# A change to a kernel

A Trainium2 kernel in raw Bass. Each change is traced through the code before it is run; then its result is given, and at the end why.

## The inputs

From the reference program:

~~~python
D_MODEL = 1024
BATCH = 1
SEQ = 512
DEPTH = 1
N_HEADS = 8
QK_NOPE_DIM = 64
QK_ROPE_DIM = 32
QK_HEAD_DIM = QK_NOPE_DIM + QK_ROPE_DIM
V_HEAD_DIM = 64
Q_LORA_RANK = 384
KV_LORA_RANK = 256
ROPE_THETA = 10000.0
Q_BLOCK = 128
SSM_WIDTH = 512
SSM_GROUP = 16
SSM_GROUPS = SSM_WIDTH // SSM_GROUP
SSM_STATE = 64
DT_MIN = 0.001
DT_MAX = 0.1
N_BRANCHES = 2
D_FF = 2816
CONV_WIDTH = 3
EPS = 1e-6
OFF_CQ = 0
OFF_CKV = OFF_CQ + Q_LORA_RANK
OFF_KR = OFF_CKV + KV_LORA_RANK
OFF_U = OFF_KR + QK_ROPE_DIM
OFF_GATE = OFF_U + SSM_WIDTH
D_IN = OFF_GATE + N_BRANCHES * D_MODEL
kernel_name = "hybrid_mla_s5_gated_convffn"
~~~

The reference program's inputs, by name, type and shape:

~~~text
x: float32 [1, 512, 1024]
positions: int32 [1, 512]
mix_norm_pre: float32 [1, 1024]
w_in: float32 [1, 1024, 3232]
q_norm: float32 [1, 384]
w_uq: float32 [1, 384, 768]
kv_norm: float32 [1, 256]
w_uk: float32 [1, 256, 512]
w_uv: float32 [1, 256, 512]
ssm_lambda_re: float32 [1, 32, 64]
ssm_lambda_im: float32 [1, 32, 64]
ssm_log_dt: float32 [1, 32]
ssm_b_re: float32 [1, 32, 64, 16]
ssm_b_im: float32 [1, 32, 64, 16]
ssm_c_re: float32 [1, 32, 16, 64]
ssm_c_im: float32 [1, 32, 16, 64]
ssm_d: float32 [1, 32, 16]
w_glu: float32 [1, 512, 512]
b_glu: float32 [1, 512]
w_branch_attn: float32 [1, 512, 1024]
w_branch_ssm: float32 [1, 512, 1024]
b_gate: float32 [1, 2048]
w_out: float32 [1, 1024, 1024]
mix_norm_post: float32 [1, 1024]
ffn_norm_pre: float32 [1, 1024]
w_up: float32 [1, 1024, 5632]
conv_w: float32 [1, 3, 5632]
conv_b: float32 [1, 5632]
w_down: float32 [1, 2816, 1024]
ffn_norm_post: float32 [1, 1024]
~~~

## The kernel

This version passes the check below. Parts that the changes do not touch are left out, as marked.

~~~python
from contextlib import ExitStack
import math
import numpy as np
import concourse.bass as bass
from concourse import mybir
from concourse.alu_op_type import AluOpType as ALU
ACT = mybir.ActivationFunctionType
F32 = mybir.dt.float32
F32R = mybir.dt.float32r
I32 = mybir.dt.int32
AX_X = mybir.AxisListType.X
P = 128
D = 1024
L = 512
NH = 8
NOPE = 64
ROPE = 32
QK = NOPE + ROPE
VD = 64
# ... lines 20 to 22 left out
GROUPS = 32
GH = 16
NS = 64
FF = 2816
EPS = 1e-6
TT = L // P
KD = D // P
KQ = RQ // P
# ... lines 31 to 33 left out
NU = WS // P
HG = NH // 2
CH = 512
RING = 4
HALF = 2 * GH
PAIRS = GROUPS // 2
SUB = 4
NC = L // SUB
# ... lines 42 to 47 stand in the diff
EXP_TAYLOR = [1 / math.factorial(n) for n in range(8)]
MASKED = -3.0e38
GATES_FIRST = 3
GATES_SSM = (3, 2, 2, 1)
# ... lines 52 to 54 left out
V_BANK = (0, 1, 3, 4)
# ... lines 56 to 103 left out
V_QN, V_KVN = 0, KQ
V_BG = V_KVN + KKV
# ... lines 106 to 121 stand in the diff
    with ctx:
        def at(name, offset, shape, dt=F32):
            return nc.alloc_sbuf_tensor_at(name, shape, dt, offset=BASE + offset)
        raw = at("raw", 0, [P, RING, CH])
        w_hi = at("w_hi", 8 * KB, [P, RING, CH], F32R)
        w_lo = at("w_lo", 16 * KB, [P, RING, CH], F32R)
# ... lines 128 to 139 stand in the diff
        hb_glu = at("hb_glu", 62 * KB + 192, [P, NU])
        R = 62 * KB + 256
        def reg(name, kb, shape, dt=F32):
            return at(name, R + int(kb * KB), shape, dt)
        x_sq = reg("x_sq", 0, [P, 2, D])
# ... lines 145 to 150 stand in the diff
        kr_f = reg("kr_f", 139, [P, L])
        cos_t = reg("cos_t", 141, [P, L])
# ... lines 153 to 158 left out
        ang = reg("ang", 87, [P, L])
# ... lines 160 to 163 left out
        rot_c = reg("rot_c", 36, [P, PAIRS, NC])
        rot_s = reg("rot_s", 44, [P, PAIRS, NC])
        ab = reg("ab", 52, [P, SUB, 2, PAIRS, GH])
        ca = reg("ca", 60, [P, SUB + 1, 2, PAIRS, GH])
# ... lines 168 to 176 left out
        m_t = reg("m_t", 103, [P, 2, L])
        s_hi = reg("s_hi", 107, [P, 2, PPT, NC], F32R)
# ... lines 179 to 186 stand in the diff
        q_hi, q_lo, k_hi, k_lo = q_hl[:, 0], q_hl[:, 1], k_hl[:, 0], k_hl[:, 1]
        v_hi = reg("v_hi", 60, [P, TT, L], F32R)
        v_lo = reg("v_lo", 68, [P, TT, L], F32R)
        pT_hi = reg("pT_hi", 76, [P, TT, L], F32R)
        pT_lo = reg("pT_lo", 84, [P, TT, L], F32R)
        qr_hl = reg("qr_hl", 76, [P, 2, L], F32R)
        prob = reg("prob", 92, [P, 2, L])
        at_f = reg("at_f", 96, [P, NU, L])
# ... lines 195 to 217 left out
        ps = ctx.enter_context(nc.psum_tensor("ps", [P, 8, L], F32))
        def sem(name):
            return ctx.enter_context(nc.semaphore(name))
        x_landed = [sem(f"x_landed{t}") for t in range(TT)]
        raw_landed = [sem(f"raw_landed{s}") for s in range(RING)]
        (g_landed, vec_landed, pos_landed, small_landed, bc_landed, x1_landed, gmid_landed,
# ... lines 224 to 230 stand in the diff
        x_transposed, xT_rounded, xT_split = sem("x_transposed"), sem("xT_rounded"), sem("xT_split")
        x1_ready = sem("x1_ready")
        c_copied, c_squared, c_sums, c_totals = sem("c_copied"), sem("c_squared"), sem("c_sums"), sem("c_totals")
        c_ms, c_rms, cn_ready, cn_rounded, cn_split = (
            sem("c_ms"), sem("c_rms"), sem("cn_ready"), sem("cn_rounded"), sem("cn_split"))
        angle_ready, sine_ready = sem("angle_ready"), sem("sine_ready")
        kr_ready, kr_rounded, kr_split = sem("kr_ready"), sem("kr_rounded"), sem("kr_split")
        gate_done = sem("gate_done")
        v_rounded, v_split = sem("v_rounded"), sem("v_split")
        q_rounded, q_split, k_rounded, k_split = sem("q_rounded"), sem("q_split"), sem("k_rounded"), sem("k_split")
        qr_ready, qr_rounded, qr_split = sem("qr_ready"), sem("qr_rounded"), sem("qr_split")
        scores_done, max_ready, exp_done, probs_ready = sem("scores_done"), sem("max_ready"), sem("exp_done"), sem("probs_ready")
        probs_transposed, pT_rounded, pT_split = sem("probs_transposed"), sem("pT_rounded"), sem("pT_split")
        at_copied = sem("at_copied")
        heads_done, at_rounded, at_split = sem("heads_done"), sem("at_rounded"), sem("at_split")
# ... lines 246 to 251 stand in the diff
            sem("bu_done"), sem("states_ready"), sem("states_rounded"), sem("states_split"))
        y_summed, y_done, y_rounded, y_split = sem("y_summed"), sem("y_done"), sem("y_rounded"), sem("y_split")
        glu_tanh, glu_ready, ss_rounded, ss_split = sem("glu_tanh"), sem("glu_ready"), sem("ss_rounded"), sem("ss_split")
        mg_ready, mg_rounded, mg_split = sem("mg_ready"), sem("mg_rounded"), sem("mg_split")
        tokens_summed = sem("tokens_summed")
# ... lines 257 to 264 left out
        def sm(name):
            return small[:, SI[name], :]
# ... lines 267 to 313 left out
        def _(pe):
            def three(o, wh, wl, xh, xl, start, stop):
                pe.matmul(o, wh, xh, start=start, stop=False, skip_group_check=True)
                pe.matmul(o, wh, xl, start=False, stop=False, skip_group_check=True)
                return pe.matmul(o, wl, xh, start=False, stop=stop, skip_group_check=True)
# ... lines 319 to 357 left out
            def gate_tiles(n):
                for _ in range(n):
                    gate_half(gate[0], 0)
                    gate_half(gate[0], 1)
                    gate[0] += 1
# ... lines 363 to 370 left out
            def system(it):
                pe.wait_ge(blocks_ready, 8 * (it + 1))
                if it == 0:
                    pe.wait_ge(kr_ready, 1)
                    pe.wait_ge(c_ms, 2)
                    pe.wait_ge(u_split, NU)
                else:
                    pe.wait_ge(ba_split, it)
                    pe.wait_ge(ca_split, it)
                for c in range(2):
                    for q in range(PPT):
                        last = pe.transpose(ps[:, c, q * P:(q + 1) * P],
                                            ba_blk[:, c, q, :, :].rearrange("p s h -> p (s h)"), ident[:, :])
                last.then_inc(ba_transposed, 1)
                for q in range(PPT):
                    for c in range(2):
                        last = pe.matmul(ps[0:HALF, 2, q * P:(q + 1) * P], ba_blk[:, c, q, SUB - 1, :],
                                         ca_blk[:, c, q, 0:SUB, :].rearrange("p s h -> p (s h)"),
                                         start=(c == 0), stop=(c == 1), skip_group_check=True)
                last.then_inc(kn_done, 1)
            def state_inputs(it):
# ... lines 392 to 394 left out
                for c in range(2):
                    for q in range(PPT):
                        last = three(ps[:, 3 + c, q * NC:(q + 1) * NC], ba_hi[:, c, q, :], ba_lo[:, c, q, :],
                                     u_hi[:, it, q, :], u_lo[:, it, q, :], True, True)
                last.then_inc(bu_done, 1)
            def outputs(it):
# ... lines 401 to 404 left out
                for q in range(PPT):
# ... lines 406 to 408 left out
                    for c in range(2):
                        last = three(o, ca_hi[:, c, q, :, :].rearrange("p s h -> p (s h)"),
                                     ca_lo[:, c, q, :, :].rearrange("p s h -> p (s h)"),
                                     s_hi[:, c, q, :], s_lo[:, c, q, :], False, c == 1)
                last.then_inc(y_summed, 1)
            system(0)
            gate_tiles(GATES_FIRST - 2)
            for it in range(NU):
                state_inputs(it)
                if it:
                    outputs(it - 1)
                if it + 1 < NU:
                    gate_tiles(1)
                    system(it + 1)
                    gate_tiles(GATES_SSM[it] - 1)
                else:
                    gate_tiles(GATES_SSM[it])
            pe.wait_ge(cn_split, KQ + KKV)
            pe.wait_ge(ca_split, NU)
            pe.wait_ge(inputs_read, NU)
            for kk in range(KKV):
# ... lines 430 to 432 left out
                for t in range(TT):
                    tok = slice(t * P, (t + 1) * P)
                    last = three(ps[:, V_BANK[t], :], cn_hi[:, KQ + kk, tok], cn_lo[:, KQ + kk, tok],
# ... lines 436 to 438 left out
            UNITS = HG * TT
            for g in range(2):
# ... lines 441 to 454 left out
                for m, bank in enumerate((3, 0)):
                    for k in range(KKV):
                        cols = slice((2 * m + k) * P, (2 * m + k + 1) * P)
                        last = three(ps[:, bank, :], w_hi[:, s, cols], w_lo[:, s, cols],
                                     cn_hi[:, KQ + k, :], cn_lo[:, KQ + k, :], k == 0, k == KKV - 1)
                last.then_inc(chunks_multiplied, 1)
                pe.wait_ge(q_split, HG * (g + 1))
# ... lines 462 to 467 stand in the diff
                        pe.wait_ge(exp_done, UNITS * g + u - 1)
# ... lines 469 to 475 stand in the diff
                    pe.wait_ge(probs_ready, UNITS * g + u + 1)
                    for j in range(u % TT + 1):
                        last = pe.transpose(ps[:, 2 + u % 2, j * P:(j + 1) * P],
                                            prob[:, u % 2, j * P:(j + 1) * P], ident[:, :])
                    last.then_inc(probs_transposed, 1)
                def values(h):
                    head = HG * g + h
                    pe.wait_ge(pT_split, UNITS * g + TT * (h + 1))
                    if head >= 2:
                        pe.wait_ge(at_copied, 2 * (head // 2))
                    pair = slice((head // 2) * P, (head // 2 + 1) * P)
                    for j in range(TT):
                        last = three(ps[:, 4 + h % 2, j * P:L], v_hi[:, j, pair], v_lo[:, j, pair],
                                     pT_hi[:, j, j * P:L], pT_lo[:, j, j * P:L], j == 0, j == TT - 1)
                    last.then_inc(heads_done, 1)
                half, halves = 0, 2 * GATES_ATTN[g]
# ... lines 492 to 501 stand in the diff
                gate[0] += GATES_ATTN[g]
            pe.wait_ge(y_split, NU)
# ... lines 504 to 605 left out
        def _(act):
            act.dma_start(small[:, 0:3, :], ssm_small).then_inc(small_landed, 16)
            for t in range(TT):
                act.dma_start(x_in[:, t, :], x_t[t, :, :]).then_inc(x_landed[t], 16)
                if t == 0:
# ... lines 611 to 616 stand in the diff
                act.activation(squares, src, ACT.Square, accum_out=st(0, n)).then_inc(sq_summed, 1)
            def root(n):
                act.wait_ge(ms_ready, n + 1)
                act.activation(st(2, n), st(1, n), ACT.Sqrt).then_inc(rms_ready, 1)
            def round_xT(n):
                t = n % TT
                act.wait_ge(x_transposed, n + 1)
                for b in range(2):
# ... lines 625 to 632 stand in the diff
                    act.wait_ge(sq_summed, t - 1)
                square_sum(PRE + t, x_sq[:, t % 2, :], x_in[:, t, :])
                root(PRE + t)
# ... lines 636 to 641 stand in the diff
            act.activation(cos_t[:, :], ang[:, :], ACT.Sin).then_inc(sine_ready, 1)
            act.wait_ge(angle_ready, 4)
            act.activation(sm("cs"), sm("r"), ACT.Sin).then_inc(sine_ready, 1)
# ... lines 645 to 656 left out
            def gate_tanh(n):
                act.wait_ge(chunks_multiplied, END[("gate", n)])
                act.activation(gates[:, n, :], ps[:, 6 + n % 2, :], ACT.Tanh, bias=hb_gate[:, n:n + 1],
                               scale=0.5).then_inc(gate_done, 1)
# ... lines 661 to 665 left out
            def blocks(it):
                pr = slice(it * PPT, (it + 1) * PPT)
# ... lines 668 to 672 left out
                for c in range(2):
                    for e in range(2):
                        rows, cols = slice(NS * e, NS * (e + 1)), slice(GH * e, GH * (e + 1))
                        act.activation(ba_blk[rows, c, :, :, cols], ab[rows, :, c, pr, :].rearrange("p s q h -> p q s h"),
# ... lines 677 to 682 stand in the diff
                    act.wait_ge(bu_done, it)
                for c in range(2):
                    act.activation(ba_hi[:, c, :, :], ps[:, c, :].rearrange("p (q n) -> p q n", q=PPT),
                                   ACT.Copy).then_inc(ba_rounded, 1)
# ... lines 687 to 709 left out
            gate_tanhs(1)
# ... lines 711 to 716 stand in the diff
            for it in range(NU):
# ... lines 718 to 725 left out
                if it == 0:
                    for j in range(KQ + KKV):
                        act.wait_ge(cn_ready, j + 1)
# ... lines 729 to 734 stand in the diff
            activate(NU - 1)
            for e, col in enumerate((V_EVEN, V_ODD)):
                act.activation(kr_hl[:, 0, e, :], kr_f[:, :], ACT.Copy, scale=vec[:, col:col + 1]).then_inc(kr_rounded, 1)
            UNITS = HG * TT
            scale = 1.0 / math.sqrt(QK)
            for g in range(2):
# ... lines 741 to 754 left out
                for m, bank in enumerate((4, 5)):
                    act.wait_ge(chunks_multiplied, END[("uq", 3 * g + m)])
                    for e in range(2):
                        act.activation(q_hi[0:NOPE, 2 * m + e, :], ps[e * NOPE:(e + 1) * NOPE, bank, :],
                                       ACT.Copy, scale=scale).then_inc(q_rounded, 1)
                act.wait_ge(chunks_multiplied, END[("uk", g)])
                for m, bank in enumerate((3, 0)):
                    for e in range(2):
                        act.activation(k_hi[0:NOPE, 2 * m + e, :], ps[e * NOPE:(e + 1) * NOPE, bank, :],
                                       ACT.Copy).then_inc(k_rounded, 1)
                def copy_pair(pair):
                    act.wait_ge(heads_done, HG * g + 2 * pair + 2)
                    for e in range(2):
                        act.activation(at_f[e * VD:(e + 1) * VD, 2 * g + pair, :], ps[e * VD:(e + 1) * VD, 4 + e, :],
                                       ACT.Copy).then_inc(at_copied, 1)
                half = 0
                for t in range(UNITS + 3):
                    if t == 12:
                        copy_pair(0)
                    if t < UNITS:
                        n = (t % TT + 1) * P
                        act.wait_ge(max_ready, UNITS * g + t + 1)
                        if t >= 2:
                            act.wait_ge(probs_transposed, UNITS * g + t - 1)
                        act.activation(prob[:, t % 2, 0:n], ps[:, t % 2, 0:n], ACT.Exp, bias=rowst[:, 0, t % 4:t % 4 + 1],
                                       accum_out=rowst[:, 1, t % 4:t % 4 + 1]).then_inc(exp_done, 1)
                    if 2 <= t < UNITS + 2:
                        u = t - 2
                        i = u % TT
                        act.wait_ge(probs_transposed, UNITS * g + u + 1)
                        if u >= TT or g:
                            act.wait_ge(heads_done, HG * g + u // TT)
                        act.activation(pT_hi[:, 0:i + 1, i * P:(i + 1) * P],
                                       ps[:, 2 + u % 2, 0:(i + 1) * P].rearrange("p (j n) -> p j n", n=P),
                                       ACT.Copy).then_inc(pT_rounded, 1)
                    if g and t in Y_STEPS:
                        j = Y_STEPS.index(t)
                        act.activation(y_hi[:, j, :], y_f[j][:, :], ACT.Copy).then_inc(y_rounded, 1)
                    if t - 1 in GATE_STEPS[g]:
                        half += 1
                        if half % 2 == 0:
                            gate_tanhs(1)
                copy_pair(1)
            act.wait_ge(at_copied, NH)
            for j in range(NU):
                act.activation(at_hi[:, j, :], at_f[:, j, :], ACT.Copy).then_inc(at_rounded, 1)
            for m in range(NU):
# ... lines 802 to 804 left out
                act.activation(glu_t[:, m % 2, :], ps[:, m, :], ACT.Tanh, bias=hb_glu[:, m:m + 1],
                               scale=0.5).then_inc(glu_tanh, 1)
# ... lines 807 to 865 left out
        def _(dve):
            steps = [0]
            def link(ins):
                ins.then_inc(dve_step, 1)
                steps[0] += 1
                dve.wait_ge(dve_step, steps[0])
            def tt(o, a, b, op):
                link(dve.tensor_tensor(o, a, b, op))
            def ts(o, a, s1, s2, op0, op1):
                link(dve.tensor_scalar(o, a, s1, s2, op0, op1))
            def stt(o, a, s, b, op0, op1):
                link(dve.scalar_tensor_tensor(out=o, in0=a, scalar=s, in1=b, op0=op0, op1=op1))
# ... lines 878 to 901 left out
            def exponential(o, y):
                n, r, p = sm("n"), sm("r"), sm("p")
                ts(sm("y"), y, -90.0, 89.0, ALU.max, ALU.min)
                ts(n, sm("y"), 1.0 / math.log(2), ROUND, ALU.mult, ALU.add)
                ts(n, n, ROUND, None, ALU.subtract, ALU.bypass)
                stt(r, n, -LN2[0], sm("y"), ALU.mult, ALU.add)
                stt(r, n, -LN2[1], r, ALU.mult, ALU.add)
                ts(p, r, EXP_TAYLOR[7], None, ALU.mult, ALU.bypass)
                for c in EXP_TAYLOR[6:0:-1]:
                    stt(p, p, c, r, ALU.add, ALU.mult)
                ts(p, p, 1.0, None, ALU.add, ALU.bypass)
                ts(n, n, -127.0, 128.0, ALU.max, ALU.min)
                ts(n, n, 127.0, None, ALU.add, ALU.bypass)
# ... lines 915 to 934 stand in the diff
                if t == 0:
# ... lines 936 to 940 left out
                if t:
# ... lines 942 to 948 stand in the diff
            clamp(ang[:, :], 2)
            dve.wait_ge(sine_ready, 2)
            quarter_turn(ang[:, :], ang_k[:, :])
            clamp(ang[:, :], 3)
            dve.wait_ge(sine_ready, 3)
# ... lines 954 to 993 stand in the diff
                    for q in range(PPT):
                        o = (slice(HALF * s, HALF * (s + 1)), j, q, slice(None))
                        ins = dve.tensor_tensor(u_lo[o], ps[HALF * q:HALF * (q + 1), j, s::SUB], u_hi[o].bitcast(F32), ALU.subtract)
# ... lines 997 to 1023 stand in the diff
            dve.wait_ge(compacts_ready, 1)
            link(dve.tensor_copy(kn_hi[:, :, :, :].rearrange("p q s h -> p (q s h)"), m_t[:, 0, :]))
            link(dve.tensor_copy(kn_lo[:, :, :, :].rearrange("p q s h -> p (q s h)"), m_t[:, 0, :]))
# ... lines 1027 to 1046 left out
            def split_inputs(it):
                for c in range(2):
                    dve.wait_ge(ba_rounded, 2 * it + c + 1)
                    ins = dve.tensor_tensor(ba_lo[:, c, :, :], ps[:, c, :].rearrange("p (q n) -> p q n", q=PPT),
                                            ba_hi[:, c, :, :].bitcast(F32), ALU.subtract)
                    if c:
                        ins.then_inc(ba_split, 1)
            def own_kernel():
                return ps[0:HALF, 2, :].rearrange("p (q t h) -> p q t h", q=PPT, t=SUB)
            def add_skip(it):
                eye = ident[0:HALF, 0:HALF].unsqueeze(1).to_broadcast([HALF, PPT, HALF])
                dd = d_skip[:, it * PPT:(it + 1) * PPT].unsqueeze(2).to_broadcast([HALF, PPT, HALF])
                dt_ = m_t[0:HALF, 0, 0:PPT * HALF].rearrange("p (q h) -> p q h", q=PPT)
                tt(dt_, eye, dd, ALU.mult)
                dve.wait_ge(kn_done, it + 1)
                own = own_kernel()
                dve.tensor_tensor(own[:, :, 0, :], own[:, :, 0, :], dt_, ALU.add).then_inc(skip_added, 1)
            def split_outputs(it):
# ... lines 1065 to 1069 left out
                for s in range(SUB):
                    o = (slice(HALF * s, HALF * (s + 1)), slice(None), slice(s, SUB), slice(None))
# ... lines 1072 to 1088 stand in the diff
                pr = slice(it * PPT, (it + 1) * PPT)
                link(dve.tensor_copy(decay[:, :, :], sm("m4")[:, pr].unsqueeze(2).to_broadcast([P, PPT, NC])))
# ... lines 1091 to 1096 stand in the diff
                tt(zr, br, rc, ALU.mult)
                tt(mr, bi, rs, ALU.mult)
                tt(zr, zr, mr, ALU.add)
# ... lines 1100 to 1111 left out
                dve.tensor_tensor(zi, zi, dec, ALU.add).then_inc(states_ready, 1)
                if it + 1 < NU:
                    split_inputs(it + 1)
                    add_skip(it + 1)
                dve.wait_ge(states_ready, it + 1)
# ... lines 1117 to 1122 stand in the diff
                    for j in range(KQ + KKV):
                        dve.scalar_tensor_tensor(out=c_raw[:, j, :], in0=c_raw[:, j, :], scalar=vec[:, V_QN + j:V_QN + j + 1],
# ... lines 1125 to 1135 left out
            UNITS = HG * TT
            scale = 1.0 / math.sqrt(QK)
            for g in range(2):
# ... lines 1139 to 1149 left out
                for m, bank in enumerate((3, 0)):
                    for e in range(2):
                        dve.wait_ge(k_rounded, HG * g + 2 * m + e + 1)
                        o = (slice(0, NOPE), 2 * m + e, slice(None))
                        dve.tensor_tensor(k_lo[o], ps[e * NOPE:(e + 1) * NOPE, bank, :], k_hi[o].bitcast(F32),
                                          ALU.subtract).then_inc(k_split, 1)
                for t in range(UNITS + 3):
                    if t < UNITS:
# ... lines 1158 to 1165 stand in the diff
                        u = t - 1
                        n = (u % TT + 1) * P
                        dve.wait_ge(exp_done, UNITS * g + u + 1)
# ... lines 1169 to 1284 left out
def _lay_out_stream(w):
    stream = np.zeros((NCHUNK, P, CH), np.float32)
    cols = _columns()
    tiles = CH // P
    for n, (name, part) in enumerate(ORDER):
        kind, j = name
        if name in cols:
            mat, c = cols[name]
            block = w[mat][part * CH:(part + 1) * CH][:, c]
            k = block.shape[0] // P
            stream[n, :, :k * P] = block.reshape(k, P, P).transpose(1, 0, 2).reshape(P, k * P)
        elif kind == "uk":
            block = w["w_uk"][:, j * HG * NOPE:(j + 1) * HG * NOPE]
            stream[n] = block.reshape(KKV, P, tiles // KKV, P).transpose(1, 2, 0, 3).reshape(P, CH)
        elif kind == "uv":
            stream[n] = w["w_uv"][part * P:(part + 1) * P]
        else:
            mat = w[{"w_out": "w_out", "down": "w_down"}[kind]]
            stream[n] = mat[j * P:(j + 1) * P, part * CH:(part + 1) * CH]
    return stream
def kernel(**inputs):
# ... lines 1306 to 1310 left out
    def tiles(v):
        return v.reshape(-1, P).T
# ... lines 1313 to 1319 stand in the diff
    norms = np.concatenate([a["mix_norm_pre"], a["mix_norm_post"], a["ffn_norm_pre"], a["ffn_norm_post"]], axis=0)
    def states(v):
        v = v.reshape(PAIRS, 2, NS, *v.shape[2:])
        return np.moveaxis(v, 0, 2).reshape(P, PAIRS, *v.shape[3:])
    ldt = np.broadcast_to(a["ssm_log_dt"][0][:, None], (GROUPS, NS))
    ssm_small = np.stack([states(a["ssm_lambda_re"][0]), states(a["ssm_lambda_im"][0]), states(ldt)], axis=1)
    ssm_bc = np.stack([states(a["ssm_b_re"][0]), states(a["ssm_b_im"][0]),
# ... lines 1327 to 1333 stand in the diff
    out = nc.dram_tensor("out_0_dram", _OUT, F32, kind="ExternalOutput").ap()
    build(nc, *args, out.rearrange("a l d -> (a l) d"))
    result = run(nc, [arrays], core_ids=[0])
    return result.results[0]["out_0_dram"]
~~~

## The check

Each version is built for the chip and then run in the instruction-level simulator with its race detector on. The run must end, and the outputs must be finite and agree with the reference within bounds. A version can fail by a data race, a semaphore race, a deadlock, NaN or inf, wrong values, a read of memory that it has not written, or a refusal by the build. The simulator fills memory that was never written with NaN and refuses most reads of bytes that still belong to an earlier tile.

## Change 1, to the kernel above

~~~diff
--- before.py
+++ after.py
@@ -42,6 +42,8 @@
 PPT = 4
 O_CQ, O_CKV, O_KR, O_U, O_GATE = 0, RQ, RQ + RKV, RQ + RKV + ROPE, RQ + RKV + ROPE + WS
 ROUND = 12582912.0
+TURN_UNIT = 65536.0
+TURN_IN = 0.4999999
 TWO_PI = (6.28125, 0.001934051513671875, 2 * math.pi - 6.28125 - 0.001934051513671875)
 PI_IN = 3.1415925
 LN2 = (0.693359375, math.log(2) - 0.693359375)
@@ -106,16 +108,16 @@
 V_BGLU = V_BG + NG
 V_INV = V_BGLU + NU
 V_EVEN, V_ODD, V_SIGN = V_INV + 1, V_INV + 2, V_INV + 3
-V_CONV = V_SIGN + 1
+V_QUARTER = V_SIGN + 1
+V_CONV = V_QUARTER + 1
 NV = V_CONV + 4 * 2 * NF
 S_NAMES = ["lr", "li", "ldt", "dt", "y", "n", "r", "p", "mag", "ang", "k", "sn", "cs", "ar", "ai",
            "den", "nr", "t0", "t1", "t2", "zr", "zi", "m4"]
-S_NAMES += [f"a{k}{c}" for k in (2, 3, 4) for c in "ri"]
-S_NAMES += [f"w{k}{c}" for k in (1, 2, 4, 8, 16, 32, 64, 128, 256) for c in "ri"]
+S_NAMES += ["t3", "turn", "turn_hi", "turn_lo"]
 SI = {n: i for i, n in enumerate(S_NAMES)}
 KB = 1024
 BASE = 16512
-def build(nc, w_stream, x, positions, vecs, norms, ssm_small, ssm_bc, ssm_d, out):
+def build(nc, w_stream, x, positions, vecs, steps_row, norms, ssm_small, ssm_bc, ssm_d, out):
     x_t = x.rearrange("(t p) d -> t p d", p=P)
     out_t = out.rearrange("(t p) d -> t p d", p=P)
     ctx = ExitStack()
@@ -128,12 +130,15 @@
         xT_hi = at("xT_hi", 24 * KB, [P, KD, L], F32R)
         xT_lo = at("xT_lo", 40 * KB, [P, KD, L], F32R)
         ident = at("ident", 56 * KB, [P, P])
-        causal = at("causal", 56 * KB + 512, [P, P])
+        causal_r = at("causal_r", 56 * KB + 512, [P, P], F32R)
         ones = at("ones", 57 * KB, [P, P])
         vec = at("vec", 57 * KB + 512, [P, NV])
         stat = at("stat", 58 * KB + 576, [P, 4, 4 * TT])
         rowst = at("rowst", 58 * KB + 832, [P, 4, 4])
         small = at("small", 58 * KB + 896, [P, len(S_NAMES), PAIRS])
+        pw = at("pw", 60 * KB + 512, [P, 2, SUB, PAIRS])
+        za = at("za", 61 * KB, [P, 2, SUB, PAIRS])
+        ident_r = at("ident_r", 61 * KB + 512, [P, P], F32R)
         k_int = at("k_int", 62 * KB, [P, PAIRS], I32)
         d_skip = at("d_skip", 62 * KB + 64, [HALF, PAIRS])
         hb_gate = at("hb_gate", 62 * KB + 128, [P, NG])
@@ -145,6 +150,8 @@
         x_in = reg("x_in", 20, [P, TT, D])
         xn = reg("xn", 36, [P, 2, D])
         g_mix_pre = reg("g_mix_pre", 44, [P, D])
+        causal = reg("causal", 48, [P, P])
+        turn_steps = reg("turn_steps", 145, [P, NC])
         gates = reg("gates", 113, [P, NG, L])
         c_raw = reg("c_raw", 121, [P, KQ + KKV, L])
         r_bc = reg("r_bc", 131, [P, 2, L])
@@ -179,8 +186,7 @@
         s_lo = reg("s_lo", 135, [P, 2, PPT, NC], F32R)
         decay = reg("decay", 111, [P, PPT, NC])
         bc_in = reg("bc_in", 103, [P, 4, PAIRS, GH])
-        bt = reg("bt", 107, [P, 2, PAIRS, GH])
-        rt = reg("rt", 0, [P, 2, PAIRS * NC // 2])
+        bt = reg("bt", 0, [P, 2, SUB, PAIRS, GH])
         y_f = [reg(f"y_f{i}", 20 + 2 * i, [P, L]) for i in range(NU)]
         q_hl = reg("q_hl", 28, [P, 2, HG, L], F32R)
         k_hl = reg("k_hl", 44, [P, 2, HG, L], F32R)
@@ -224,7 +230,7 @@
          gpost_landed, krope_landed, qrope_landed, out_written) = [sem(n) for n in (
              "g_landed", "vec_landed", "pos_landed", "small_landed", "bc_landed", "x1_landed",
              "gmid_landed", "gpost_landed", "krope_landed", "qrope_landed", "out_written")]
-        consts_ready = sem("consts_ready")
+        consts_ready, masks_rounded = sem("consts_ready"), sem("masks_rounded")
         weights_hi, weights_split, chunks_multiplied = sem("weights_hi"), sem("weights_split"), sem("chunks_multiplied")
         dve_step = sem("dve_step")
         sq_summed, ms_ready, rms_ready, xn_ready = sem("sq_summed"), sem("ms_ready"), sem("rms_ready"), sem("xn_ready")
@@ -246,6 +252,7 @@
         u_rounded, u_split = sem("u_rounded"), sem("u_split")
         compacts_ready, blocks_ready, ba_transposed, kn_done = (
             sem("compacts_ready"), sem("blocks_ready"), sem("ba_transposed"), sem("kn_done"))
+        turns_ready, rotations_ready = sem("turns_ready"), sem("rotations_ready")
         skip_added, ba_rounded, ba_split = sem("skip_added"), sem("ba_rounded"), sem("ba_split")
         ca_rounded, ca_split, inputs_read = sem("ca_rounded"), sem("ca_split"), sem("inputs_read")
         bu_done, states_ready, states_rounded, states_split = (
@@ -462,6 +469,7 @@
                 pe.wait_ge(k_split, HG * (g + 1))
                 pe.wait_ge(krope_landed, 16 * KROPE_DMAS)
                 pe.wait_ge(qrope_landed, 16 * QROPE_DMAS * (g + 1))
+                pe.wait_ge(masks_rounded, 2)
                 def scores(u):
                     h, i = u // TT, u % TT
                     if u >= 2:
@@ -469,7 +477,9 @@
                     tok = slice(i * P, (i + 1) * P)
                     n = (i + 1) * P
                     three(ps[:, u % 2, 0:n], q_hi[:, h, tok], q_lo[:, h, tok],
-                          k_hi[:, h, 0:n], k_lo[:, h, 0:n], True, True).then_inc(scores_done, 1)
+                          k_hi[:, h, 0:n], k_lo[:, h, 0:n], True, False)
+                    pe.matmul(ps[:, u % 2, i * P:n], ident_r[:, :], causal_r[:, :], start=False, stop=True,
+                              skip_group_check=True).then_inc(scores_done, 1)
                 def turn_probs(u):
                     if u >= 2 or g:
                         pe.wait_ge(pT_split, UNITS * g + u - 1)
@@ -492,10 +502,10 @@
                 for t in range(UNITS + 3):
                     if t >= 6 and (t - 6) % TT == 0:
                         values((t - 6) // TT)
+                    if t < UNITS:
+                        scores(t)
                     if 2 <= t < UNITS + 2:
                         turn_probs(t - 2)
-                    if t < UNITS:
-                        scores(t)
                     if half < halves and t in GATE_STEPS[g]:
                         gate_half(gate[0] + half // 2, half % 2)
                         half += 1
@@ -611,6 +621,7 @@
                     act.dma_start(g_mix_pre[:, :], norms[0:1, :].partition_broadcast(P).rearrange("p a d -> p (a d)")).then_inc(g_landed, 16)
             act.dma_start(pos_i[:, :], positions.partition_broadcast(P).rearrange("p a d -> p (a d)")).then_inc(pos_landed, 16)
             act.dma_start(vec[:, :], vecs).then_inc(vec_landed, 16)
+            act.dma_start(turn_steps[:, :], steps_row.partition_broadcast(P).rearrange("p a d -> p (a d)")).then_inc(vec_landed, 16)
             act.dma_start(bc_in[:, :, :, :], ssm_bc).then_inc(bc_landed, 16)
             act.dma_start(d_skip[:, :], ssm_d).then_inc(bc_landed, 16)
             def square_sum(n, squares, src):
@@ -625,8 +636,6 @@
                     act.activation(xT_hi[:, 4 * b:4 * b + 4, t * P:(t + 1) * P],
                                    ps[:, 2 * t + b, :].rearrange("p (k n) -> p k n", k=4),
                                    ACT.Copy).then_inc(xT_rounded, 1)
-            act.wait_ge(angle_ready, 1)
-            act.activation(sm("sn"), sm("r"), ACT.Sin).then_inc(sine_ready, 1)
             for t in range(TT):
                 act.wait_ge(x_landed[t], 16)
                 if t >= 2:
@@ -636,6 +645,8 @@
                 if t >= 1:
                     round_xT(t - 1)
             round_xT(TT - 1)
+            act.wait_ge(angle_ready, 1)
+            act.activation(sm("sn"), sm("r"), ACT.Sin).then_inc(sine_ready, 1)
             act.wait_ge(angle_ready, 2)
             act.activation(sin_t[:, :], ang[:, :], ACT.Sin).then_inc(sine_ready, 1)
             act.wait_ge(angle_ready, 3)
@@ -677,6 +688,12 @@
                                        ACT.Copy).then_inc(blocks_ready, 1)
                         act.activation(ca_blk[rows, c, :, :, cols], ca[rows, :, c, pr, :].rearrange("p s q h -> p q s h"),
                                        ACT.Copy).then_inc(blocks_ready, 1)
+            def rotations(it):
+                pr = slice(it * PPT, (it + 1) * PPT)
+                act.wait_ge(turns_ready, it + 1)
+                act.activation(rot_c[:, pr, :], rot_c[:, pr, :], ACT.Sin, bias=vec[:, V_QUARTER:V_QUARTER + 1],
+                               scale=-2 * math.pi)
+                act.activation(rot_s[:, pr, :], rot_s[:, pr, :], ACT.Sin, scale=2 * math.pi).then_inc(rotations_ready, 1)
             def round_inputs(it):
                 act.wait_ge(ba_transposed, it + 1)
                 if it:
@@ -711,6 +728,7 @@
             act.wait_ge(c_ms, 2)
             act.activation(r_bc[:, :, :], r_bc[:, :, :], ACT.Sqrt).then_inc(c_rms, 1)
             gate_tanhs(1)
+            rotations(0)
             round_inputs(0)
             round_outputs(0)
             gate_tanhs(GATES_FIRST - 2)
@@ -729,6 +747,8 @@
                         act.activation(cn_hi[:, j, :], c_raw[:, j, :], ACT.Copy).then_inc(cn_rounded, 1)
                     act.wait_ge(cn_split, KQ + KKV)
                 gate_tanhs(GATES_SSM[it] - int(it + 1 < NU))
+                if it + 1 < NU:
+                    rotations(it + 1)
             act.wait_ge(chunks_multiplied, END[("uv", 0)])
             for t in range(TT):
                 act.activation(v_hi[:, t, :], ps[:, V_BANK[t], :], ACT.Copy).then_inc(v_rounded, 1)
@@ -915,20 +935,24 @@
                 link(dve.tensor_copy(k_int[:, :], n))
                 ts(k_int[:, :], k_int[:, :], 23, None, ALU.logical_shift_left, ALU.bypass)
                 tt(o, p, k_int[:, :].bitcast(F32), ALU.mult)
-            def cmul(outs, a, b, t0, t1):
-                tt(t0, a[0], b[0], ALU.mult)
-                tt(t1, a[1], b[1], ALU.mult)
-                tt(outs[0], t0, t1, ALU.subtract)
-                tt(t0, a[0], b[1], ALU.mult)
-                tt(t1, a[1], b[0], ALU.mult)
-                tt(outs[1], t0, t1, ALU.add)
+            def together(*products):
+                for o, a, b, op in products:
+                    dve.tensor_tensor(o, a, b, op).then_inc(dve_step, 1)
+                steps[0] += len(products)
+                dve.wait_ge(dve_step, steps[0])
+            def cmul(outs, a, b, t):
+                together((t[0], a[0], b[0], ALU.mult), (t[1], a[1], b[1], ALU.mult),
+                         (t[2], a[0], b[1], ALU.mult), (t[3], a[1], b[0], ALU.mult))
+                together((outs[0], t[0], t[1], ALU.subtract), (outs[1], t[2], t[3], ALU.add))
+            dve.wait_ge(consts_ready, 5)
+            dve.tensor_copy(ident_r[:, :], ident[:, :]).then_inc(masks_rounded, 1)
+            dve.tensor_copy(causal_r[:, :], causal[:, :]).then_inc(masks_rounded, 1)
             dve.wait_ge(small_landed, 16)
             exponential(sm("dt"), sm("ldt"))
-            tt(sm("t0"), sm("lr"), sm("dt"), ALU.mult)
-            exponential(sm("mag"), sm("t0"))
             tt(sm("ang"), sm("li"), sm("dt"), ALU.mult)
             link(dve.tensor_copy(sm("r"), sm("ang")))
             reduce_angle(sm("r"), sm("k"))
+            link(dve.tensor_copy(sm("turn"), sm("r")))
             clamp(sm("r"), 1)
             for t in range(TT):
                 rsqrt_mean(PRE + t, D)
@@ -942,7 +966,7 @@
                     split_xT(t - 1)
             split_xT(TT - 1)
             dve.wait_ge(pos_landed, 16)
-            dve.wait_ge(vec_landed, 16)
+            dve.wait_ge(vec_landed, 32)
             link(dve.tensor_copy(ang[:, :], pos_i[:, :]))
             ts(ang[:, :], ang[:, :], vec[:, V_INV:V_INV + 1], None, ALU.mult, ALU.bypass)
             reduce_angle(ang[:, :], ang_k[:, :])
@@ -954,40 +978,39 @@
             ts(sin_t[:, :], sin_t[:, :], vec[:, V_SIGN:V_SIGN + 1], None, ALU.mult, ALU.bypass)
             ts(hb_gate[:, :], vec[:, V_BG:V_BG + NG], 0.5, None, ALU.mult, ALU.bypass)
             ts(hb_glu[:, :], vec[:, V_BGLU:V_BGLU + NU], 0.5, None, ALU.mult, ALU.bypass)
+            tt(sm("t0"), sm("lr"), sm("dt"), ALU.mult)
+            exponential(sm("mag"), sm("t0"))
             quarter_turn(sm("r"), sm("k"))
             clamp(sm("r"), 4)
             dve.wait_ge(sine_ready, 4)
             tt(sm("ar"), sm("mag"), sm("cs"), ALU.mult)
             tt(sm("ai"), sm("mag"), sm("sn"), ALU.mult)
-            tt(sm("t0"), sm("lr"), sm("lr"), ALU.mult)
-            tt(sm("t1"), sm("li"), sm("li"), ALU.mult)
-            tt(sm("den"), sm("t0"), sm("t1"), ALU.add)
+            t = [sm(f"t{n}") for n in range(4)]
+            ts(sm("nr"), sm("ar"), -1.0, None, ALU.add, ALU.bypass)
+            together((t[0], sm("lr"), sm("lr"), ALU.mult), (t[1], sm("li"), sm("li"), ALU.mult),
+                     (t[2], sm("nr"), sm("lr"), ALU.mult), (t[3], sm("ai"), sm("li"), ALU.mult))
+            together((sm("den"), t[0], t[1], ALU.add), (sm("zr"), t[2], t[3], ALU.add),
+                     (sm("zi"), sm("ai"), sm("lr"), ALU.mult), (sm("p"), sm("nr"), sm("li"), ALU.mult))
+            together((sm("zi"), sm("zi"), sm("p"), ALU.subtract))
             link(dve.reciprocal(sm("den"), sm("den")))
-            ts(sm("nr"), sm("ar"), -1.0, None, ALU.add, ALU.bypass)
-            tt(sm("t0"), sm("nr"), sm("lr"), ALU.mult)
-            tt(sm("t1"), sm("ai"), sm("li"), ALU.mult)
-            tt(sm("t0"), sm("t0"), sm("t1"), ALU.add)
-            tt(sm("zr"), sm("t0"), sm("den"), ALU.mult)
-            tt(sm("t0"), sm("ai"), sm("lr"), ALU.mult)
-            tt(sm("t1"), sm("nr"), sm("li"), ALU.mult)
-            tt(sm("t0"), sm("t0"), sm("t1"), ALU.subtract)
-            tt(sm("zi"), sm("t0"), sm("den"), ALU.mult)
-            a = {1: (sm("ar"), sm("ai"))}
-            for k in (2, 3, 4):
-                a[k] = (sm(f"a{k}r"), sm(f"a{k}i"))
-                cmul(a[k], a[k - 1], a[1], sm("t0"), sm("t1"))
+            together((za[:, 0, SUB - 1, :], sm("zr"), sm("den"), ALU.mult), (za[:, 1, SUB - 1, :], sm("zi"), sm("den"), ALU.mult))
+            link(dve.tensor_copy(pw[:, 0, 0, :], sm("ar")))
+            link(dve.tensor_copy(pw[:, 1, 0, :], sm("ai")))
+            a1 = (pw[:, 0, 0, :], pw[:, 1, 0, :])
+            for k in range(1, SUB):
+                cmul((pw[:, 0, k, :], pw[:, 1, k, :]), (pw[:, 0, k - 1, :], pw[:, 1, k - 1, :]), a1, t)
+                s = SUB - 1 - k
+                cmul((za[:, 0, s, :], za[:, 1, s, :]), (za[:, 0, s + 1, :], za[:, 1, s + 1, :]), a1, t)
             tt(sm("m4"), sm("mag"), sm("mag"), ALU.mult)
             tt(sm("m4"), sm("m4"), sm("m4"), ALU.mult)
-            w = {1: (sm("cs"), sm("sn"))}
-            for k in (2, 4, 8, 16, 32, 64, 128, 256):
-                w[k] = (sm(f"w{k}r"), sm(f"w{k}i"))
-                cmul(w[k], w[k // 2], w[k // 2], sm("t0"), sm("t1"))
-                tt(sm("t0"), w[k][0], w[k][0], ALU.mult)
-                tt(sm("t1"), w[k][1], w[k][1], ALU.mult)
-                tt(sm("t0"), sm("t0"), sm("t1"), ALU.add)
-                ts(sm("t0"), sm("t0"), -0.5, 1.5, ALU.mult, ALU.add)
-                tt(w[k][0], w[k][0], sm("t0"), ALU.mult)
-                tt(w[k][1], w[k][1], sm("t0"), ALU.mult)
+            turn, th, tl = sm("turn"), sm("turn_hi"), sm("turn_lo")
+            ts(turn, sm("turn"), SUB / (2 * math.pi), None, ALU.mult, ALU.bypass)
+            ts(tl, turn, ROUND, None, ALU.add, ALU.bypass)
+            ts(tl, tl, ROUND, None, ALU.subtract, ALU.bypass)
+            tt(turn, turn, tl, ALU.subtract)
+            ts(th, turn, ROUND / TURN_UNIT, None, ALU.add, ALU.bypass)
+            ts(th, th, ROUND / TURN_UNIT, None, ALU.subtract, ALU.bypass)
+            tt(tl, turn, th, ALU.subtract)
             def split_u(j):
                 dve.wait_ge(u_rounded, SUB * PPT * (j + 1))
                 for s in range(SUB):
@@ -997,27 +1020,28 @@
                         if s == SUB - 1 and q == PPT - 1:
                             ins.then_inc(u_split, 1)
             dve.wait_ge(bc_landed, 32)
-            def wide(v):
-                return v.unsqueeze(2).to_broadcast([P, PAIRS, GH])
+            def over_h(v, n):
+                return v.unsqueeze(3).to_broadcast([P, n, PAIRS, GH])
+            def over_k(v, n):
+                return v.unsqueeze(1).to_broadcast([P, n, PAIRS, GH])
             b_re, b_im, c_re, c_im = (bc_in[:, n, :, :] for n in range(4))
-            t0, t1 = bt[:, 0, :, :], bt[:, 1, :, :]
-            cmul((ab[:, SUB - 1, 0, :, :], ab[:, SUB - 1, 1, :, :]), (b_re, b_im), (wide(sm("zr")), wide(sm("zi"))), t0, t1)
-            for k in range(1, SUB):
-                s = SUB - 1 - k
-                cmul((ab[:, s, 0, :, :], ab[:, s, 1, :, :]), (ab[:, s + 1, 0, :, :], ab[:, s + 1, 1, :, :]),
-                     (wide(a[1][0]), wide(a[1][1])), t0, t1)
+            t0, t1 = bt[:, 0], bt[:, 1]
+            br4, bi4 = over_k(b_re, SUB), over_k(b_im, SUB)
+            zr4, zi4 = (over_h(za[:, c, :, :], SUB) for c in range(2))
+            together((t0, br4, zr4, ALU.mult), (t1, bi4, zi4, ALU.mult))
+            together((ab[:, :, 0, :, :], t0, t1, ALU.subtract))
+            together((t0, br4, zi4, ALU.mult), (t1, bi4, zr4, ALU.mult))
+            together((ab[:, :, 1, :, :], t0, t1, ALU.add))
             split_u(0)
             split_u(1)
+            cr4, ci4 = over_k(c_re, SUB), over_k(c_im, SUB)
+            ar4, ai4 = (over_h(pw[:, c, :, :], SUB) for c in range(2))
             link(dve.tensor_copy(ca[:, 0, 0, :, :], c_re))
             ts(ca[:, 0, 1, :, :], c_im, -1.0, None, ALU.mult, ALU.bypass)
-            for k in range(1, SUB + 1):
-                ar, ai = wide(a[k][0]), wide(a[k][1])
-                tt(t0, c_re, ar, ALU.mult)
-                tt(t1, c_im, ai, ALU.mult)
-                tt(ca[:, k, 0, :, :], t0, t1, ALU.subtract)
-                tt(t0, c_re, ai, ALU.mult)
-                tt(t1, c_im, ar, ALU.mult)
-                stt(ca[:, k, 1, :, :], t0, -1.0, t1, ALU.mult, ALU.subtract)
+            together((t0, cr4, ar4, ALU.mult), (t1, ci4, ai4, ALU.mult))
+            together((ca[:, 1:SUB + 1, 0, :, :], t0, t1, ALU.subtract))
+            together((t0, cr4, ai4, ALU.mult), (t1, ci4, ar4, ALU.mult))
+            stt(ca[:, 1:SUB + 1, 1, :, :], t0, -1.0, t1, ALU.mult, ALU.subtract)
             link(dve.memset(ba_blk[:, :, :, :, :], 0.0))
             link(dve.memset(ca_blk[:, :, :, :, :], 0.0))
             dve.memset(m_t[:, 0, :], 0.0).then_inc(compacts_ready, 1)
@@ -1072,17 +1096,25 @@
                     ins = dve.tensor_tensor(kn_lo[o], own_kernel()[:, :, 0:SUB - s, :], kn_hi[o].bitcast(F32), ALU.subtract)
                     if s == SUB - 1:
                         ins.then_inc(ca_split, 1)
-            link(dve.memset(rot_c[:, :, 0:1], 1.0))
-            link(dve.memset(rot_s[:, :, 0:1], 0.0))
-            m = 1
-            while m < NC:
-                if 2 * m == NC:
-                    split_inputs(0)
-                    add_skip(0)
-                wr, wi = (v.unsqueeze(2).to_broadcast([P, PAIRS, m]) for v in w[SUB * m])
-                s0, s1 = (rt[:, c, 0:PAIRS * m].rearrange("p (q n) -> p q n", q=PAIRS) for c in range(2))
-                cmul((rot_c[:, :, m:2 * m], rot_s[:, :, m:2 * m]), (rot_c[:, :, 0:m], rot_s[:, :, 0:m]), (wr, wi), s0, s1)
-                m *= 2
+            def rotation_angles(it):
+                pr = slice(it * PPT, (it + 1) * PPT)
+                n = turn_steps[:, :].unsqueeze(1).to_broadcast([P, PPT, NC])
+                th, tl = (sm(v)[:, pr].unsqueeze(2).to_broadcast([P, PPT, NC]) for v in ("turn_hi", "turn_lo"))
+                a, b = rot_s[:, pr, :], rot_c[:, pr, :]
+                tt(a, n, th, ALU.mult)
+                ts(b, a, ROUND, None, ALU.add, ALU.bypass)
+                ts(b, b, ROUND, None, ALU.subtract, ALU.bypass)
+                tt(a, a, b, ALU.subtract)
+                tt(b, n, tl, ALU.mult)
+                tt(a, a, b, ALU.add)
+                ts(a, a, TURN_IN, -TURN_IN, ALU.min, ALU.max)
+                dve.tensor_scalar(b, a, -1.0, None, ALU.mult, ALU.bypass).then_inc(dve_step, 1)
+                steps[0] += 1
+                dve.wait_ge(dve_step, steps[0])
+                dve.tensor_tensor(b, a, b, ALU.max).then_inc(turns_ready, 1)
+            rotation_angles(0)
+            split_inputs(0)
+            add_skip(0)
             zr, zi, mr, mi = z_t[:, 0, :], z_t[:, 1, :], m_t[:, 0, :], m_t[:, 1, :]
             dec = decay[:, :, :].rearrange("p q n -> p (q n)")
             for it in range(NU):
@@ -1091,6 +1123,7 @@
                 link(dve.memset(decay[:, :, 0:1], 0.0))
                 dve.wait_ge(bu_done, it + 1)
                 rc, rs = (r[:, pr, :].rearrange("p q n -> p (q n)") for r in (rot_c, rot_s))
+                dve.wait_ge(rotations_ready, it + 1)
                 br, bi = ps[:, 3, :], ps[:, 4, :]
                 if it:
                     dve.wait_ge(states_rounded, it)
@@ -1117,6 +1150,8 @@
                 dve.wait_ge(states_rounded, it + 1)
                 dve.tensor_tensor(s_lo[:, :, :, 1:NC], z_t[:, :, :].rearrange("p c (q n) -> p c q n", q=PPT)[:, :, :, 0:NC - 1],
                                   s_hi[:, :, :, 1:NC].bitcast(F32), ALU.subtract).then_inc(states_split, 1)
+                if it + 1 < NU:
+                    rotation_angles(it + 1)
                 if it == 0:
                     dve.wait_ge(c_rms, 1)
                     link(dve.reciprocal(r_bc[:, :, :], r_bc[:, :, :]))
@@ -1158,8 +1193,6 @@
                         i = t % TT
                         n = (i + 1) * P
                         dve.wait_ge(scores_done, UNITS * g + t + 1)
-                        own = ps[:, t % 2, i * P:n]
-                        tt(own, own, causal[:, :], ALU.add)
                         dve.tensor_reduce(rowst[:, 0, t % 4:t % 4 + 1], ps[:, t % 2, 0:n], AX_X, ALU.max,
                                           negate=True).then_inc(max_ready, 1)
                     if 1 <= t < UNITS + 1:
@@ -1313,7 +1346,7 @@
     rows = np.arange(P)
     inv = (np.float32(10000.0) ** (-np.arange(0, ROPE, 2, dtype=np.float32) / np.float32(ROPE))).astype(np.float32)
     shape_columns = np.stack([inv[rows % (ROPE // 2)], (rows % ROPE < ROPE // 2), (rows % ROPE >= ROPE // 2),
-                              np.where(rows < P // 2, 1.0, -1.0)], axis=1).astype(np.float32)
+                              np.where(rows < P // 2, 1.0, -1.0), np.full(P, math.pi / 2)], axis=1).astype(np.float32)
     conv_rows = np.concatenate([a["conv_w"][0], a["conv_b"]], axis=0)
     vecs = np.concatenate([tiles(a["q_norm"][0]), tiles(a["kv_norm"][0]), tiles(a["b_gate"][0]), tiles(a["b_glu"][0]),
                            shape_columns, tiles(conv_rows)], axis=1)
@@ -1327,7 +1360,8 @@
                        states(a["ssm_c_re"][0].transpose(0, 2, 1)), states(a["ssm_c_im"][0].transpose(0, 2, 1))], axis=1)
     ssm_d = a["ssm_d"][0].reshape(PAIRS, HALF).T
     nc = bacc.Bacc("TRN2", target_bir_lowering=False, num_devices=1)
-    arrays = {"w_stream": _lay_out_stream(w), "x": a["x"][0], "positions": a["positions"], "vecs": vecs, "norms": norms,
+    arrays = {"w_stream": _lay_out_stream(w), "x": a["x"][0], "positions": a["positions"], "vecs": vecs,
+              "steps_row": np.arange(NC, dtype=np.float32)[None, :], "norms": norms,
               "ssm_small": ssm_small, "ssm_bc": ssm_bc, "ssm_d": ssm_d}
     arrays = {f"in_{n}_dram": np.ascontiguousarray(v) for n, v in arrays.items()}
     args = [nc.dram_tensor(n, v.shape, mybir.dt.from_np(v.dtype), kind="ExternalInput").ap() for n, v in arrays.items()]
~~~

### Trace

1. Hunks, in order.
- Constants TURN_UNIT and TURN_IN; V_QUARTER column; S_NAMES loses the `a*`/`w*` names and gains t3, turn, turn_hi, turn_lo.
- New buffers: `causal_r` at 56K+512, `pw` at 60K+512, `za` at 61K, `ident_r` at 61K+512, `causal` moved to region 48, `turn_steps` at region 145, `bt` moved to region 0 and widened; `rt` removed.
- New semaphores masks_rounded, turns_ready, rotations_ready.
- PE: the causal mask is added by a fourth matmul; scores(t) moves ahead of turn_probs(t-2).
- ACT: one more DMA on vec_landed; the `sn` sine moves after round_xT; rotations(it) is added.
- DVE: `together` and a batched cmul; mask copies; `mag` exponential moved; powers in pw/za; turn split; ab and ca built in wide operations; rotation_angles; mask add removed.
- Host: a pi/2 column and steps_row.

2. Column and DMA counts. The shape columns go from 4 to 5 (inv, even, odd, sign, quarter), matching V_INV to V_QUARTER. With 5+16+4+5+176 = 206 columns, vec takes 824 bytes from 58880 to 59704, below stat at 59968. vec_landed now gets two increments of 16, and DVE waits 32. ACT's later use of vec for the quarter bias follows turns_ready, itself after that wait. This closes.

3. Top of the region: is there room for `turn_steps`? It starts at 16512 + 63744 + 148480 = 228736 and takes 512 bytes, ending at 229248. The Trainium skill gives 224 KiB active per partition, 229376 bytes. It fits, ending 128 bytes below that figure.

4. Mask path. `ident_r` and `causal_r` are written as F32R by DVE copies after consts_ready 5, each incrementing masks_rounded; PE waits for 2. The producers of consts_ready are left out. The old `causal` at region 48 lies in rot_s (44 to 52), but both copies precede the rotation writes by many linked DVE steps. The group is start, then start=False with stop=True on the last matmul, same bank u%2, and scores_done moves to that last matmul. Since 0 * -3e38 is 0 and the masked value stays finite, no NaN arises. Closed.

5. Does the new PE order lock? scores(t) waits exp_done t-1, meaning exp for t-2. That exp waits probs_transposed t-3, which turn_probs(t-4) supplied at trip t-2. For t=2: exp_done 1 needs only scores(0). For t=15: exp_done 14 needs probs_transposed 12, supplied at trip 13. No cycle.

6. Rotation handshakes. rotation_angles(0) ends with turns_ready 1 before split_inputs(0) waits for ba_rounded. ACT runs rotations(0) before round_inputs(0), so each side is fed. At it=0 DVE calls rotation_angles(1) before its cn work, and ACT's cn work precedes rotations(1). DVE reads rot at it=1 after rotations_ready 2. No cycle at the last trip, as it=3 issues neither. The two ACT Sin calls share one increment on the second; the Trainium skill gives ScalarE as strict FIFO. The argument for cos is pi/2 - 2*pi*|a| with |a| at most 0.4999999, inside the range.

7. Space of `small`. The printed names count lr, li, ldt, dt, y, n, r, p, mag, ang, k, sn, cs, ar, ai = 15, then den, nr, t0, t1, t2, zr, zi, m4 = 8, so 23, plus 4 new = 27. Each is 16*4 = 64 bytes, 1728 in all. The start is 59392 + 896 = 60288, the end 62016. `pw` starts at 61440 + 512 = 61952. Are the 64 shared bytes live in both? The last name, turn_lo, is index 26 at 60288 + 1664 = 61952 to 62016. `pw[:, 0, 0, :]` is the first 64 bytes of pw: 61952 to 62016. They are the same bytes.

8. Lifetime of that overlap. `link(dve.tensor_copy(pw[:, 0, 0, :], sm("ar")))` puts Re(a) there, and the cmul loop for k=1,2,3 reads it correctly. Then `ts(tl, turn, ROUND, None, ALU.add, ALU.bypass)` through `tt(tl, turn, th, ALU.subtract)` overwrite it with the low part of the turn. Afterwards `ar4` comes from `over_h(pw[:, c, :, :], SUB)`, and `(t0, cr4, ar4, ALU.mult)` reads index 0 as turn_lo. th is rounded at the spacing 2^-16 around 192, so turn_lo is at most 2^-17. Re(a) is replaced by almost 0 in ca[:, 1], both parts. All accesses are linked on DVE, so no race is reported.

9. Reach. ca index 1 goes into ca_blk, used in the own kernel (`ca_blk[:, c, q, 0:SUB]`) and the state outputs. Finite but wrong entries of `ca` enter the SSM products of every group. turn_lo itself stays good, so rotations are unaffected by this alias.

10. Moved exponential. Formerly `mag` was computed before `r` received the angle. Now `tt(sm("t0"), ...)` and `exponential(sm("mag"), sm("t0"))` stand between the angle and `quarter_turn(sm("r"), sm("k"))`. exponential holds `n, r, p = sm("n"), sm("r"), sm("p")` and writes `stt(r, n, -LN2[0], sm("y"), ...)`. Does anything reload r? No printed line does; `turn` saves the angle but quarter_turn takes sm("r"). So cs becomes the sine of a quarter turn past the exponential's remainder, not the cosine of the state angle. The ACT read for `sn` is finished, as sine_ready 3 has been waited for, so again no race. `ar = mag*cs` is computed from the wrong angle, and zr, zi and every power from that `ar`.

11. `together` itself: in `cmul` the batches write four distinct temporaries and then two outputs, waiting between them. za is written from zr, zi and den, and then zr is not needed. In-place targets such as zi minus p sit in a batch of their own. `bt` at 0 to 8K overlays x_sq, whose ACT squares were consumed through the statistics before that point. These close.

12. Weighing. Steps 8 and 10 are both certain on every schedule, need no timing, and give finite numbers: ar and ai each stay bounded by mag, and no unwritten byte is read. Nothing found blocks the build, the semaphores or the race detector before the comparison. The forecast is a completed run with an SSM branch that departs from the reference.

Verdict before the run: it gives wrong values (chance of passing: 3 in 100).

### Result

The version read memory that it had not written, or went out of bounds.

~~~text
RuntimeError: Attempt to read data for sbuf tensor pw_61 (id: 18) accessed memory that's potentially conflicting with
  - small_60 (line 126, 
~~~

## Trying a fix

Steps 7 and 8 found it: `pw_61` is `pw`, `small_60` is `small`, sharing bytes 61952 to 62016; the message is cut after line 126. Moving `stat`, `rowst` and `small` down 64 bytes uses the gap above `vec`. Step 10's lost `r` is mended too.

~~~diff
--- before.py
+++ after.py
@@ -134,7 +134,7 @@
         ones = at("ones", 57 * KB, [P, P])
         vec = at("vec", 57 * KB + 512, [P, NV])
-        stat = at("stat", 58 * KB + 576, [P, 4, 4 * TT])
-        rowst = at("rowst", 58 * KB + 832, [P, 4, 4])
-        small = at("small", 58 * KB + 896, [P, len(S_NAMES), PAIRS])
+        stat = at("stat", 58 * KB + 512, [P, 4, 4 * TT])
+        rowst = at("rowst", 58 * KB + 768, [P, 4, 4])
+        small = at("small", 58 * KB + 832, [P, len(S_NAMES), PAIRS])
         pw = at("pw", 60 * KB + 512, [P, 2, SUB, PAIRS])
         za = at("za", 61 * KB, [P, 2, SUB, PAIRS])
@@ -979,9 +979,9 @@
             ts(hb_gate[:, :], vec[:, V_BG:V_BG + NG], 0.5, None, ALU.mult, ALU.bypass)
             ts(hb_glu[:, :], vec[:, V_BGLU:V_BGLU + NU], 0.5, None, ALU.mult, ALU.bypass)
-            tt(sm("t0"), sm("lr"), sm("dt"), ALU.mult)
-            exponential(sm("mag"), sm("t0"))
             quarter_turn(sm("r"), sm("k"))
             clamp(sm("r"), 4)
             dve.wait_ge(sine_ready, 4)
+            tt(sm("t0"), sm("lr"), sm("dt"), ALU.mult)
+            exponential(sm("mag"), sm("t0"))
             tt(sm("ar"), sm("mag"), sm("cs"), ALU.mult)
             tt(sm("ai"), sm("mag"), sm("sn"), ALU.mult)
~~~

`vec` ends at 59704; `stat` now starts at 59904, `rowst` at 60160, `small` at 60224, ending at 61952 exactly where `pw` begins. The exponential overwrites `r` only after `sine_ready` 4, when ACT has read it, and before `mag` is used. The remaining risk is what the stopped run never reached: the per-pass rotations, the mask matmul, and left-out tenants of the new regions. A pass is likelier than not. Chance of passing: 77 in 100.

The patched version passed the check.

The run confirms that the patched version passes the whole check; it was not run on a chip. The patch cures the overlap by giving `small` and `pw` separate bytes, without another wait, and keeps every name and buffer of the change. It gives up the earlier place of the `mag` exponential. That move shared a run with the offsets, so neither hunk is proven alone. No further printed place needs mending.

## Why change 1 failed

The deciding rule comes from the check: most reads of bytes that still belong to an earlier tile are refused, however well the accesses are ordered. In the printed order, the first `pw` read of the shared bytes after `turn_lo` is written is in `(t0, cr4, ar4, ALU.mult)`. The cut message names the two buffers but not the instruction, so that this is the refused read is inferred.

Before the change, `S_NAMES` had 47 entries, so `small` ended at 60288 + 3008 = 63296, below `k_int` at 63488, and no `pw` stood between.

A chip would be harmed too, by the code's own order: `ca[:, 1]` would be built from a turn remainder in place of Re(a). This was not run.

The trace in hindsight. Steps 7 and 8 found the overlap and its bytes correctly. The error is in step 12, which goes from "no unwritten byte is read. Nothing found blocks the build, the semaphores or the race detector before the comparison" to the false forecast of "a completed run"; the verdict of wrong values repeats it. Linking on DVE orders the accesses and answers only the race question. Step 12 never tested ownership, although the addresses and the check were both printed. The refusal stops the run before any output is compared.

Step 10's second fault is real in the printed code: `exponential` writes `sm("r")` before `quarter_turn(sm("r"), sm("k"))`. The patched version lacks it, because it places the exponential after `dve.wait_ge(sine_ready, 4)`. Its effect on values was not run alone, and the body of `quarter_turn` is left out, so that it uses the overwritten `r` is inferred from its arguments.

The byte sums for `vec`, `turn_steps`, `small` and `pw` recount correctly.

To carry over. When buffers are placed by hand, compare the end of each with the next start in bytes, also where a name list sets the size. If two overlap and one is read on the shared bytes after the other's write, ordered behind it and with no new write of its own there in between, the check refuses most such reads: forecast the checker's refusal of that read ahead of wrong values.
